# A change to a kernel

A Trainium2 kernel in raw Bass. Each change is traced through the code before it is run; then its result is given, and at the end why.

## The inputs

From the reference program:

~~~python
D_MODEL = 2048
BATCH = 1
SEQ = 256
DEPTH = 1
CTX_LEN = 256
GRID_W = 64
HEAD_DIM = 128
DA_HEADS = 8
DA_HALF = HEAD_DIM // 2
MLA_HEADS = 8
MLA_NOPE = 128
MLA_ROPE = 64
MLA_V = 128
Q_RANK = 384
KV_RANK = 256
ROPE_DIM = 64
ROPE_BASE = 10000.0
D_FF = 5632
CONV_W = 3
N_MOD = 6
EPS = 1e-6
Q_BLOCK = 128
DA_WIDTH = DA_HEADS * HEAD_DIM
MLA_WIDTH = MLA_HEADS * MLA_V
MIX_WIDTH = DA_WIDTH + MLA_WIDTH
MLA_QK = MLA_NOPE + MLA_ROPE
IN_WIDTH = 3 * DA_WIDTH + Q_RANK + KV_RANK + MLA_ROPE
DA_SCALE = 1.0 / math.sqrt(DA_HALF)
MLA_SCALE = 1.0 / math.sqrt(MLA_QK)
DEPTH_2 = 2
DN_QK_HEADS = 8
DN_V_HEADS = 16
DN_DK = 128
DN_DV = 128
DN_CONV = 4
DN_CHUNK = 64
SW_HEADS = 8
SW_PATTERNS = ((128, 1), (512, 4), (2048, 16))
SW_GROUPS = 3
SW_BLOCK = 128
ROPE_THETA = 500000.0
ROPE_DIM_2 = HEAD_DIM // 4
SC_WIDTH = 3072
SC_CONV = 3
A_Q = DN_QK_HEADS * DN_DK
A_K = DN_QK_HEADS * DN_DK
A_V = DN_V_HEADS * DN_DV
A_Z = A_V
B_Q = SW_GROUPS * SW_HEADS * HEAD_DIM
B_Z = B_V
def setup_inputs(seed=0):
    out = dict(first_inputs(seed))
    for name, value in second_inputs(seed + 1).items():
        if name != "x":
            out[name + "_2"] = value
    return out
def setup_inputs(seed=0):
    import zlib
    import numpy as np
    out = dict(_drawn_inputs(seed))
    spreads = {}
    factors = {'norm1_w': 4.827,
     'q_norm_w': 8.0,
     'kv_norm_w': 8.0,
     'lambda_q1': 4.41,
     'lambda_q2': 64.0,
     'lambda_k2': 3.883,
     'subln_w': 3.724,
     'conv_b': 8.0,
     'norm2_w': 4.902}
    for name, (base, spread) in spreads.items():
        noise = np.random.default_rng([zlib.crc32(name.encode()), seed]).standard_normal(out[name].shape)
        drawn = base * np.exp(spread * noise) if base else spread * noise
        out[name] = __import__('jax').numpy.asarray(drawn.astype(out[name].dtype))
    for name, factor in factors.items():
        out[name] = (out[name] * factor).astype(out[name].dtype)
    return out
~~~

## The kernel

This version passes the check below. Parts that the changes do not touch are left out, as marked.

~~~python
import math
from contextlib import ExitStack
import numpy as np
import concourse.bass as bass
from concourse import mybir
F32 = mybir.dt.float32
F32R = mybir.dt.float32r
ALU = mybir.AluOpType
ACT = mybir.ActivationFunctionType
AX = mybir.AxisListType.X
P = 128
SEQ = 256
TILES = SEQ // P
D = 2048
KT = D // P
# ... lines 16 to 18 left out
RING = 4
EPS = 1e-6
HEADS = 8
# ... lines 22 to 51 left out
MIX_KT = 24
# ... lines 53 to 56 left out
ADA_COLS = D // CHUNK
# ... lines 58 to 67 left out
class Count:
    def __init__(self, engine, sem):
        self.engine, self.sem, self.n, self.loop_at = engine, sem, 0, None
    def begin(self, i, first, per_turn):
        self.loop_at = (i, first, per_turn, self.n)
    def end(self, last):
        i, first, per_turn, start = self.loop_at
# ... lines 75 to 88 left out
        self.p0, self.c0 = pieces, accs
# ... lines 90 to 94 left out
def build_program(nc, A, out):
    with ExitStack() as ctx:
        sems = {}
        def sem(name):
            if name not in sems:
                sems[name] = ctx.enter_context(nc.semaphore(name))
            return sems[name]
# ... lines 102 to 111 left out
        def region(start, end):
            pos = [start]
            def put(name, shape, dt=F32):
                t = place(name, shape, dt, at=pos[0])
                pos[0] += (int(np.prod(shape[1:])) * 4 + 31) // 32 * 32
                assert pos[0] <= end, (name, pos[0] - end)
                return t
            return put
        raw = [place(f"raw{s}", [P, GROUP, CHUNK]) for s in range(RING)]
        w_hi = [place(f"w_hi{s}", [P, GROUP, CHUNK], F32R) for s in range(RING)]
        w_lo = [place(f"w_lo{s}", [P, GROUP, CHUNK], F32R) for s in range(RING)]
        A0 = top[0]
        a_hi = place("a_hi", [P, KT, SEQ], F32R)
        a_lo = place("a_lo", [P, KT, SEQ], F32R)
        B0 = top[0]
        b_hi = place("b_hi", [P, MIX_KT, SEQ], F32R)
        b_lo = place("b_lo", [P, MIX_KT, SEQ], F32R)
# ... lines 129 to 141 left out
        condf = place("condf", [P, KT, 2])
# ... lines 143 to 146 left out
        C = {}
# ... lines 148 to 151 left out
        m1 = col[:, pos:pos + 2 * KT].rearrange("p (k j) -> p k j", j=2)
        sh1 = col[:, pos + 2 * KT:pos + 4 * KT].rearrange("p (k j) -> p k j", j=2)
        pos += 4 * KT
# ... lines 155 to 168 left out
        layer("wo", A["w_o"][0], 4, KT, 4)
        layer("up0", A["w_up"][0], 12, KT, 4)
        layer("down0", A["w_down"][0], 4, 24, 8, k0=0)
        layer("up1", A["w_up"][0], 10, KT, 4)
        layer("down1", A["w_down"][0], 4, 20, 8, k0=24)
        hyb = A["hyb_w_in_2"][0]
        for name, chunks in HYBRID:
            layer(name, hyb, chunks, KT, 4)
        layer("hout", A["hyb_w_out_2"][0], 4, 24, 8)
        layer("scin", A["sc_w_in_2"][0], 4 * SC_W // CHUNK, KT, 4)
# ... lines 179 to 181 left out
        MOD = dram("mod_rows", (2, ADA_COLS, CHUNK))
# ... lines 183 to 194 left out
        def load_piece(sp, L, p, kt, n_k, c_at, ncols=CHUNK, i=None, step=0):
            s = p % RING
            if p >= N_PROJ + RING or i is not None:
                sp.wait_ge(sem("lo_done"), at(p - RING + 1, i, step))
# ... lines 199 to 202 left out
        def load_chunk(sp, L, n, c_at, ncols=CHUNK, i=None, step=0, skip=0):
# ... lines 204 to 206 left out
        def split_hi(act, L, n, g, ncols=CHUNK, i=None, step=0):
            p, n_k = L.p0 + n * L.per + g, L.groups[g][1]
            s = p % RING
            act.wait_ge(sem(f"landed{s}"), at(16 * (p // RING + 1 - LAND0[s]), i, step * 16 // RING))
            act.wait_ge(sem("piece_used"), at(p - RING + 1, i, step))
            nc.scalar.activation(w_hi[s][:, 0:n_k, 0:ncols], raw[s][:, 0:n_k, 0:ncols], ACT.Copy
                                 ).then_inc(sem("hi_done"), 1)
        def split_lo(dve, L, n, g, ncols=CHUNK, i=None, step=0):
            p, n_k = L.p0 + n * L.per + g, L.groups[g][1]
            s = p % RING
# ... lines 217 to 220 left out
        def split_chunk(split, eng, L, n, ncols=CHUNK, i=None, step=0, hooks={}, skip=0):
            for g in range(L.per):
                if g in hooks:
                    hooks[g]()
                if g >= skip:
                    split(eng, L, n, g, ncols, i, step)
            if "end" in hooks:
                hooks["end"]()
# ... lines 229 to 233 left out
        def matmul_chunk(pe, L, n, c, acts, ncols=CHUNK, i=None, step=0, cstep=0, hooks={}, by_tile=False):
            for j in range(len(acts)):
                wait_acc_free(pe, c + j, i, cstep)
            tail = L.per - RING if by_tile else L.per
            for g, (kt0, n_k) in enumerate(L.groups[:tail]):
                if g in hooks:
                    hooks[g]()
                p = L.p0 + n * L.per + g
                s = p % RING
                pe.wait_ge(sem("lo_done"), at(p + 1, i, step))
                for k in range(n_k):
                    kt = kt0 + k
                    for j, (hi, lo) in enumerate(acts):
                        for t in range(TILES):
                            o = ps[:, acc_pair(c + j) + t, 0:ncols]
                            h, l = hi(kt, t), lo(kt, t)
                            nc.tensor.matmul(o, h, w_hi[s][:, k, 0:ncols], start=kt == 0, stop=False)
                            nc.tensor.matmul(o, h, w_lo[s][:, k, 0:ncols], start=False, stop=False)
                            last = nc.tensor.matmul(o, l, w_hi[s][:, k, 0:ncols], start=False,
                                                    stop=kt == L.groups[-1][0] + L.groups[-1][1] - 1)
                last.then_inc(sem("piece_used"), 1)
            if by_tile:
                hi, lo = acts[0]
                for t in range(TILES):
                    for g, (kt0, n_k) in enumerate(L.groups[tail:]):
                        p = L.p0 + n * L.per + tail + g
                        s = p % RING
                        pe.wait_ge(sem("lo_done"), p + 1)
                        for kt in range(kt0, kt0 + n_k):
                            o = ps[:, acc_pair(c) + t, 0:ncols]
                            h, l, k = hi(kt, t), lo(kt, t), kt - kt0
                            nc.tensor.matmul(o, h, w_hi[s][:, k, 0:ncols], start=kt == 0, stop=False)
                            nc.tensor.matmul(o, h, w_lo[s][:, k, 0:ncols], start=False, stop=False)
                            last = nc.tensor.matmul(o, l, w_hi[s][:, k, 0:ncols], start=False,
                                                    stop=kt == L.groups[-1][0] + L.groups[-1][1] - 1)
                        if t == 1:
                            last.then_inc(sem("piece_used"), 1)
                    if t == 0:
                        last.then_inc(sem("tile_done"), 1)
# ... lines 273 to 280 stand in the diff
            eng.wait_ge(sem("piece_used"), at(L.p0 + (n + 1) * L.per, i, step))
        def tile_of(buf, first=0):
            return lambda kt, t: buf[:, first + kt, t * P:(t + 1) * P]
        RAW_PROJ = 2
        LAND0 = [N_PROJ // RING - N_PROJ // RAW_PROJ] * RAW_PROJ + [N_PROJ // RING] * (RING - RAW_PROJ)
        N_FIRST = N_ADA * RING
        ADA_RING = 5
        LATE_ORDER = tuple(part * ADA_COLS + c for part in (3, 4, 2) for c in range(ADA_COLS))
        N_LATE = len(LATE_ORDER)
        UNITS = KT // 2
# ... lines 291 to 295 left out
        W0 = base + RING * GROUP * CHUNK * 4
        PIECE_BYTES = GROUP * CHUNK * 4
        BH, BL = B0 + KT * SEQ * 4, B0 + (MIX_KT + KT) * SEQ * 4
# ... lines 299 to 304 left out
        condr = put_l("condr", [P, KT, 2])
# ... lines 306 to 308 left out
        z_x = place("z_x", [P, KT, SEQ], at=A0 + KT * SEQ * 4)
        z_c = place("z_c", [P, KT, SEQ], at=B0 + MIX_KT * SEQ * 4)
        def ada_load(sp, n):
            if n >= ADA_RING:
                sp.wait_ge(sem("ada_used"), n - ADA_RING + 1)
            sp.dma_start(ada_ring[n % ADA_RING][:], A["pack_ada"][ADA_ORDER[n // RING], n % RING]
# ... lines 315 to 333 left out
        def ada_first(pe, n):
            M, g = n // RING, n % RING
# ... lines 336 to 341 left out
            for k in range(GROUP):
                last = nc.tensor.matmul(ps[32 * k:32 * k + 2, 4 + M % 2, :], condf[:, g * GROUP + k, :],
                                        ada_ring[n % ADA_RING][:, k, :], start=g == 0, stop=g == RING - 1)
# ... lines 345 to 354 left out
        def ada_copy(dve, M):
            dve.wait_ge(sem("ada_used"), RING * (M + 1))
# ... lines 357 to 359 left out
        def ada_out(dve, chain, M):
            part, c = divmod(ADA_ORDER[M], ADA_COLS)
# ... lines 362 to 396 left out
        def h_split(j):
            of_ctx, kt = z_place(j)
            return (b_hi if of_ctx else a_hi)[:, kt:kt + 2, :], (b_lo if of_ctx else a_lo)[:, kt:kt + 2, :]
        def h_form(dve, j):
            of_ctx, kt = z_place(j)
            dve.wait_ge(sem("z_done"), j + 1)
            if j >= 2:
                dve.wait_ge(sem("flip_lo"), j - 1)
# ... lines 405 to 408 left out
        def h_low(dve, j):
            hi, lo = h_split(j)
            dve.wait_ge(sem("flip_hi"), j + 1)
            nc.vector.tensor_tensor(lo, tmp_f(j), hi.bitcast(F32), ALU.subtract).then_inc(sem("flip_lo"), 1)
# ... lines 413 to 415 left out
        def ada_pe(pe):
# ... lines 417 to 419 left out
            for n in range(N_FIRST):
# ... lines 421 to 424 left out
                if n % RING == 0 and n:
                    ada_total(pe, n // RING - 1)
# ... lines 427 to 432 left out
        def ada_act(act):
# ... lines 434 to 449 left out
            for j in range(11, KT):
# ... lines 451 to 463 left out
        def x_again(sp):
            sp.wait_ge(sem("flip_t"), KT)
            for t in range(TILES):
                sp.dma_start(X[:, t, :], A["x"][0, t * P:(t + 1) * P, :]).then_inc(sem("x_in"), 16)
        def ada_dve(dve, chain):
# ... lines 469 to 507 left out
            forms(12, KT)
        NORMS = ("n1", "n1c", "n2", "n3", "fn", "n4", "ln")
        SQUARES = {"n2": 8, "n3": 16, "n4": 8, "ln": 8}
        X_PARTS = {"n2": 2, "n3": 7, "n4": 2, "ln": 3}
        DIAGS = ("n1", "n1c", "n2", "n3", "n4")
        FLIPS = {"h": KT, "lat": 7, "mix": KT // 2, "n2": KT // 2, "n3": KT // 2,
                 "mix2": MIX_KT // 2, "n4": KT // 2}
        FLIP_BANKS = {"mix": 4, "n3": 2, "mix2": 2, "n4": 2}
        def flips_before(name):
            return sum(list(FLIPS.values())[:list(FLIPS).index(name)])
        def copies_before(name):
            return sum(FLIPS[k] for k in list(FLIPS)[:list(FLIPS).index(name)] if k not in FLIP_BANKS)
        def wait_rms(eng, name):
            eng.wait_ge(sem("norm_rms"), NORMS.index(name) + 1)
        def wait_diag(eng, name):
            eng.wait_ge(sem("norm_diag"), DIAGS.index(name) + 1)
        def wait_flipped(eng, name):
            eng.wait_ge(sem("flip_lo"), flips_before(name) + FLIPS[name])
        def squares_until(name, k):
            return TILES * 2 + sum(list(SQUARES.values())[:list(SQUARES).index(name)]) + k
        def x_part_until(name, k):
            return sum(list(X_PARTS.values())[:list(X_PARTS).index(name)]) + k
# ... lines 530 to 536 left out
        def x_squares(act, name, L, n, tiles=range(TILES)):
            c = L.c0 + n
            for t in tiles:
                if n == 3 and t == 0:
                    act.wait_ge(sem("x_part"), x_part_until(name, 1))
                else:
                    act.wait_ge(sem(f"acc_free{c % 2}"), c // 2 + 1)
                square_part(act, name, x_cols(n, t), n, t, 2 * n + t)
        def sum_parts(dve, name, s_at, squares, group=0):
            dve.wait_ge(sem("norm_ss"), squares_until(name, squares))
            nc.vector.reduce_sum(stat[:, s_at:s_at + TILES], part[:, 8 * group:8 * group + 8].rearrange("p (t n) -> p t n", t=TILES),
                                 AX).then_inc(sem("x_part"), 1)
# ... lines 549 to 554 left out
        def norm_stats_act(act, name, srcs, n_ch, s_at):
            for t, src in enumerate(srcs):
                nc.scalar.activation(sq_scratch(n_ch), src, ACT.Square, accum_out=stat[:, s_at + t:s_at + t + 1]
                                     ).then_inc(sem("norm_ss"), 1)
                act.wait_ge(sem("norm_ss"), TILES * NORMS.index(name) + t + 1)
# ... lines 560 to 564 left out
        def norm_diag_dve(dve, name, n, s_at, chain, diag=diag):
            wait_rms(dve, name)
            chain.done(nc.vector.reciprocal(stat[:, s_at:s_at + n], stat[:, s_at:s_at + n]))
            for t in range(n):
                last = nc.vector.tensor_scalar(diag[:, t, :], ident[:], stat[:, s_at + t:s_at + t + 1], None, ALU.mult)
            last.then_inc(sem("norm_diag"), 1)
        def flip_bank(name, j):
            return 6 if name == "mix2" and j < 2 else 4 + j % FLIP_BANKS.get(name, 2)
# ... lines 573 to 578 stand in the diff
                pe.wait_ge(sem("flip_lo"), flips_before(name) + 1)
            elif j >= n_banks:
                pe.wait_ge(sem("flip_f"), copies_before(name) + j - 1)
            for k in range(2):
                for t in range(TILES):
                    last = flip(ps[:, flip_bank(name, j), (k * TILES + t) * P:(k * TILES + t + 1) * P], src(2 * j + k, t), right(t))
            last.then_inc(sem("flip_t"), 1)
        def norm_factor_dve(dve, name, s_at, chain):
# ... lines 587 to 597 left out
        EARLY_HI = {2: {7: (0, 1)}, 3: {3: (2, 3), "end": (4, 5)}}
        EARLY_LO = {2: {7: (0, 1)}, 3: {4: (2, 3), "end": (4, 5)}}
# ... lines 600 to 605 left out
        def early_lo(dve, name, first, n):
            return {g: (lambda pairs=pairs: flip_lo(dve, name, pairs, c_of("norm_w_2", first), a_hi, a_lo))
                    for g, pairs in EARLY_LO.get(n, {}).items()}
        def x_hooks(pe, name, before, L):
            def ready(g):
# ... lines 611 to 613 left out
                pe.wait_ge(sem("flip_lo"), flips_before(name) + (kt + n_k + 1) // 2)
# ... lines 615 to 619 left out
        def flip_hooks(pe, L, name, src, right, first_wait, ready=None, first=0):
# ... lines 621 to 631 left out
            def before(g):
# ... lines 633 to 635 left out
                pe.wait_ge(sem("flip_lo"), flips_before(name) + pairs_for(g))
            return {g: (lambda g=g: before(g)) for g in range(L.per)}
        def flip_dve(dve, name, n_pairs, scale, shift, hi, lo, hooks={}):
            m = flips_before(name)
            def low(j):
                dve.wait_ge(sem("flip_hi"), m + j + 1)
                nc.vector.tensor_tensor(lo[:, 2 * j:2 * j + 2, :], tmp_f(j), hi[:, 2 * j:2 * j + 2, :].bitcast(F32),
                                        ALU.subtract).then_inc(sem("flip_lo"), 1)
            for j in range(n_pairs):
# ... lines 645 to 647 left out
                if j >= 2:
                    dve.wait_ge(sem("flip_lo"), m + j - 1)
# ... lines 650 to 663 left out
        def flip_hi(act, name, pairs, scale, hi):
            for j in pairs:
                act.wait_ge(sem("flip_t"), flips_before(name) + j + 1)
                for k in [slice(0, 2)] if name in ("mix", "mix2") else [slice(0, 1), slice(1, 2)]:
# ... lines 668 to 670 left out
        def flip_lo(dve, name, pairs, scale, hi, lo):
            for j in pairs:
                dve.wait_ge(sem("flip_hi"), flips_before(name) + j + 1)
                for k in [slice(0, 2)] if name in ("mix", "mix2") else [slice(0, 1), slice(1, 2)]:
                    kt = slice(2 * j + k.start, 2 * j + k.stop)
                    last = nc.vector.scalar_tensor_tensor(lo[:, kt, :], flipped_pair(name, j)[:, k, :], scale(kt.start),
                                                          hi[:, kt, :].bitcast(F32), ALU.mult, ALU.subtract)
                last.then_inc(sem("flip_lo"), 1)
# ... lines 679 to 684 left out
        mix_scale = lambda kt: C["subln_w"] if kt < HEADS else 1.0
        mix2_scale = lambda kt: C["dn_norm_w_2"] if kt < DN_V else 1.0
        def c_of(name, first=0):
# ... lines 688 to 703 left out
        GROUPS = {"in": k_groups(KT, 4), "lat_q": k_groups(KT, 4), "lat_kv": k_groups(KT, 4), "uk": [(0, KV_RANK // P)],
# ... lines 705 to 743 left out
        def proj_sp(sp):
# ... lines 745 to 747 left out
            for p in range(3, N_PROJ):
                if p + RAW_PROJ < N_PROJ:
                    proj_load(sp, p + RAW_PROJ)
                if p in ATT_FIRST:
                    att_first_sp(sp, ATT_FIRST.index(p))
# ... lines 753 to 761 left out
        def proj_hi(act, p):
            _, n_k, ncols = piece(p)
            s = p % RING
            if p == 2:
                act.wait_ge(sem("flip_t"), KT)
# ... lines 767 to 769 left out
            if p >= RING:
                act.wait_ge(sem("piece_used"), p - RING + 1)
            nc.scalar.activation(w_hi[s][:, 0:n_k, 0:ncols], raw[p % RAW_PROJ][:, 0:n_k, 0:ncols], ACT.Copy
                                 ).then_inc(sem("hi_done"), 1)
        def proj_lo(dve, p):
            _, n_k, ncols = piece(p)
            s = p % RING
            if p == 2:
                dve.wait_ge(sem("flip_t"), KT)
# ... lines 779 to 854 left out
        def lat_low(dve, m):
            dve.wait_ge(sem("flip_hi"), LAT0 + m + 1)
            nc.vector.tensor_tensor(lat_lo[m][:], lat_f[m % 2][:], lat_hi[m][:].bitcast(F32), ALU.subtract
                                    ).then_inc(sem("flip_lo"), 1)
        def lat_evict(dve, ms):
            for k, m in enumerate(ms):
                _, name, r = lat_source(m, 0)
                dve.wait_ge(sem("flip_t"), LAT0 + ms[-1] + 1)
                if m >= 2:
                    dve.wait_ge(sem("flip_lo"), LAT0 + m - 1)
# ... lines 865 to 899 left out
        def late_total(pe, M):
            pe.wait_ge(sem("late_used"), UNITS * (M + 1))
            part, c = divmod(LATE_ORDER[M], ADA_COLS)
            if part == 2:
                last = nc.tensor.matmul(ps[0:CT, 7, :], sel4[:, c, :], run[M % 2][:], start=c == 0, stop=c == ADA_COLS - 1)
# ... lines 905 to 910 left out
        def late_out(dve, chain, M):
            part, c = divmod(LATE_ORDER[M], ADA_COLS)
            kt = slice(c * CT, (c + 1) * CT)
            if part == 2 and c < ADA_COLS - 1:
# ... lines 915 to 922 left out
            if part == 4 and c == ADA_COLS - 1:
                dve.wait_ge(sem("cols_out"), N_ADA + M + 1)
                chain.done(nc.vector.scalar_tensor_tensor(C["m2"], C["s2"], 1.0, C["norm2_w"], ALU.add, ALU.mult))
        def gate_out(dve, which, bank):
            dve.wait_ge(sem("gate_b_in"), 16 * (which + 1))
            nc.vector.tensor_tensor(gate_rows[which][0:CT, :], ps[0:CT, bank, :], gate_bias[which][0:CT, :],
                                    ALU.add).then_inc(sem("gate_row"), 1)
        def late_store(act, which):
            act.wait_ge(sem("gate_row"), which + 1)
            act.dma_start(MOD[which], gate_rows[which][0:CT, :]).then_inc(sem("mod_stored"), 16)
        def proj_dve(dve, chain):
            dve.wait_ge(sem("flip_lo"), KT)
# ... lines 935 to 951 left out
        def tile_list(tiles, first, k0=0):
            return lambda kt, t: tiles[first + kt][:, t * P:(t + 1) * P]
        def proj_acts(kind):
# ... lines 955 to 958 left out
            return [(tile_of(a_hi), tile_of(a_lo)), (tile_of(b_hi), tile_of(b_lo))]
        def proj_piece(pe, p, steps=None):
# ... lines 961 to 965 left out
            if steps is None or 0 in steps:
# ... lines 967 to 974 left out
                if j in (K0, QL):
                    pe.wait_ge(sem("flip_lo"), 4 * (g + 1))
                if kind in SHORT:
                    pe.wait_ge(sem("flip_lo"), LAT0 + 7)
                pe.wait_ge(sem("lo_done"), p + 1)
            s = p % RING
# ... lines 981 to 1022 left out
        WO = layers["wo"]
# ... lines 1024 to 1029 left out
        def att_load_qk(eng, h, i=None):
            par = h % 2
            if h < HEADS:
                w = head_col(h, i, HD)
                w = w if i is None else eng.snap(w)
                srcs = (PROJ[SEQ:2 * SEQ, bass.ds(w, HD)], PROJ[:, OFF_K:][:, bass.ds(w, HD)])
                dsts = (q_in[par][:, :, 0:HD], k_in[par][:])
            else:
                wq, wk = head_col(h - HEADS, i, NOPE + ROPE), head_col(h - HEADS, i, NOPE + VD)
                if i is not None:
                    wq, wk = eng.snap(wq), eng.snap(wk)
                srcs = (PQ[:, bass.ds(wq, NOPE + ROPE)], PKV[:, bass.ds(wk, NOPE)])
                dsts = (q_in[par][:], k_in[par][:])
            for d, s_ in zip(dsts, srcs):
                eng.dma_start(d, tok(s_)).then_inc(sem(f"at_qk_in{par}"), 16)
        def att_load_v(sp, h, i=None):
            if h < HEADS:
                w = head_col(h, i, HD)
                src = PROJ[:, OFF_V:][:, bass.ds(w if i is None else sp.snap(w), HD)]
            else:
                w = head_col(h - HEADS, i, NOPE + VD)
                src = PKV[:, NOPE:][:, bass.ds(w if i is None else sp.snap(w), VD)]
            if h >= 2:
# ... lines 1053 to 1059 stand in the diff
                return raw[kt % RING][:].rearrange("p k n -> p (k n)")
            return g2_row[kt % 2][:]
        def g2_load(sp, kt):
            if kt == 0:
                sp.wait_ge(sem("mod_stored"), 16)
            if kt == G2_ATT:
                sp.wait_ge(sem("at_kT"), 2 * HEADS)
                sp.wait_ge(sem("at_roped"), 2 * HEADS)
            if kt >= G2_ATT + 2:
                sp.wait_ge(sem("late_used"), N_UNITS + kt - 1)
            elif RING <= kt < G2_ATT:
                sp.wait_ge(sem("late_used"), N_UNITS + kt - RING + 1)
            sp.dma_start(g2_slot(kt), A["w_ada"][0][kt * P:(kt + 1) * P, 5 * D:6 * D]).then_inc(sem(f"late_in{kt % RING}"), 16)
        def g2_add(dve, kt, c):
            cols = slice(c * CHUNK, (c + 1) * CHUNK)
            w, cs, acc = g2_slot(kt)[:, cols], condf[:, kt, 0:1], g2_run[:, cols]
            if c == 0:
                dve.wait_ge(sem(f"late_in{kt % RING}"), 16 * (N_UNITS // RING + kt // RING + 1))
                if kt:
                    dve.wait_ge(sem("late_used"), N_UNITS + kt)
            if kt == 0:
                last = nc.vector.tensor_scalar(acc, w, cs, None, ALU.mult)
            else:
                last = nc.vector.scalar_tensor_tensor(acc, w, cs, acc, ALU.mult, ALU.add)
            if c == ADA_COLS - 1:
                last.then_inc(sem("late_used"), 1)
        def g2_total(pe):
            pe.wait_ge(sem("late_used"), N_UNITS + KT)
            for c in range(ADA_COLS):
                last = nc.tensor.matmul(ps[0:CT, 5, :], sel4[:, c, :], g2_run[:, c * CHUNK:(c + 1) * CHUNK], start=c == 0,
                                        stop=c == ADA_COLS - 1)
# ... lines 1091 to 1106 left out
        def all_stored(eng):
            eng.wait_ge(sem("stored_x"), 16 * X_STORED[-1])
            eng.wait_ge(sem("stored_c"), 16 * C_STORED[-1])
        def att_sp(sp):
# ... lines 1111 to 1113 left out
            for kt in range(4):
                g2_load(sp, kt)
            gate_bias_load(sp, 1)
            x_again(sp)
            loaded = RING
            for h in range(2, 2 * HEADS):
# ... lines 1120 to 1122 left out
                while loaded < G2_ATT and loaded < g2_rows(2 * h - 2) + RING:
                    g2_load(sp, loaded)
                    loaded += 1
            for kt in range(loaded, G2_ATT):
                g2_load(sp, kt)
            for g, (kt, n_k) in enumerate(WO.groups):
                sp.wait_ge(sem("late_used"), N_UNITS + G2_ATT - RING + g + 1)
                load_piece(sp, WO, WO.p0 + g, kt, n_k, 0)
            for kt in range(G2_ATT, G2_ATT + 2):
                g2_load(sp, kt)
        def rotate(chain, name, parts, i=None):
# ... lines 1134 to 1151 left out
        def att_rope(pool, chain, h, i=None):
# ... lines 1153 to 1240 left out
        def over_heads(eng, emit, chain=None, per=0):
            for first in (0, HEADS):
                emit(first)
                with eng.Fori(0, 3) as i:
# ... lines 1245 to 1248 left out
                    if chain:
                        chain.end(3)
                emit(first + 7)
        def att_pe(pe):
# ... lines 1253 to 1255 left out
            pe.wait_ge(sem("gate_row"), 1)
# ... lines 1257 to 1326 left out
        def att_max(dve, chain, u, i=None):
# ... lines 1328 to 1335 left out
        def att_weights(dve, chain, u, i=None):
# ... lines 1337 to 1348 left out
                dve.wait_ge(sem("at_wflip"), ev2(u - 1, i))
            nc.vector.scalar_tensor_tensor(wt[par][:], ex[par][:, 1, :], mx[par][:, 7:8], ex[par][:, 0, :], ALU.mult, ALU.add
                                           ).then_inc(sem("at_w"), 1)
        def att_out(dve, u, i=None):
            h, t = u // 2, u % 2
# ... lines 1354 to 1360 stand in the diff
        def g2_adds(dve, u):
            first = sum(G2_ADDS[:u])
            for n in range(first, first + G2_ADDS[u]):
                g2_add(dve, n // ADA_COLS, n % ADA_COLS)
        def lambda_dve(dve, chain):
# ... lines 1366 to 1421 left out
        def residual(dve, chain, L, n, m, scaled=False):
            c = L.c0 + n
            chunk_done(dve, L, n)
            dve.wait_ge(sem(f"gate_in{m % 2}"), 16 * (m // 2 + 1))
            g = gate[m % 2][:].unsqueeze(1).to_broadcast([P, TILES, CHUNK])
            nc.vector.tensor_tensor(gated[:], ps[:, acc_pair(c):acc_pair(c) + 2, :], g, ALU.mult
                                    ).then_inc(sem("res_mul"), 1)
            dve.wait_ge(sem("res_mul"), m + 1)
            if m == 0:
                dve.wait_ge(sem("x_in"), 16 * 2 * TILES)
            cols = slice(n * CHUNK, (n + 1) * CHUNK)
            nc.vector.tensor_tensor(X[:, :, cols], X[:, :, cols], gated[:], ALU.add
                                    ).then_inc(sem(f"acc_free{c % 2}"), 1)
            if scaled:
                dve.wait_ge(sem(f"acc_free{c % 2}"), c // 2 + 1)
                scale_part(dve, n, slice(0, TILES))
        def residual_tile(dve, chain, L, m, t, scaled=False):
            n = 3
            c = L.c0 + n
            tile_done(dve, L, n, t)
            if t == 0:
                dve.wait_ge(sem(f"gate_in{m % 2}"), 16 * (m // 2 + 1))
                chain.done(nc.vector.tensor_tensor(gated[:, t], ps[:, acc_pair(c) + t, :], gate[m % 2][:], ALU.mult))
            else:
                nc.vector.tensor_tensor(gated[:, t], ps[:, acc_pair(c) + t, :], gate[m % 2][:], ALU.mult
                                        ).then_inc(sem("res_mul"), 1)
                dve.wait_ge(sem("res_mul"), m + 1)
            last = nc.vector.tensor_tensor(x_cols(n, t), x_cols(n, t), gated[:, t], ALU.add)
            if t == 1:
                last.then_inc(sem(f"acc_free{c % 2}"), 1)
                if scaled:
                    dve.wait_ge(sem(f"acc_free{c % 2}"), c // 2 + 1)
            elif scaled:
                chain.done(last)
            else:
                last.then_inc(sem("x_part"), 1)
            if scaled:
                scale_part(dve, n, slice(t, t + 1))
        fw_g = [place(f"fw_g{i}", [P, D // 2], at=b + 4 * SEQ * 4) for i, b in enumerate((BH, BL))]
        xg = stg[1]
        def scale_sp(sp):
            chunk_done(sp, DOWN[0], 3)
# ... lines 1464 to 1483 left out
        def plain_squares(act, n):
            c = DOWN[1].c0 + n
# ... lines 1486 to 1488 left out
        mix = (tile_of(b_hi), tile_of(b_lo))
        hx = (tile_of(a_hi), tile_of(a_lo))
        def wo_sp(sp):
            sp.wait_ge(sem("at_dve"), 3)
            for n in range(4):
# ... lines 1494 to 1504 stand in the diff
                split(eng, L, 0, g, w)
        def wo_act(act):
            for n in range(4):
                hooks = {"end": lambda: x_squares(act, "n2", WO, n - 1)} if n else {
                    "end": lambda: flip_hi(act, "mix", (4, 5), mix_scale, b_hi)}
                if n == 1:
                    hooks[1] = lambda: flip_hi(act, "mix", (6, 7), mix_scale, b_hi)
                split_chunk(split_hi, act, WO, n, skip=3 if n == 0 else 0, hooks=hooks)
# ... lines 1513 to 1525 stand in the diff
        for L in UP:
            assert L.c0 % 2 == 0
        ff = tmp[:].rearrange("p a (k s) -> p (a k) s", s=SEQ)
        def ff_pair(q, j):
            return j + (UP[0].chunks // 2 if q else 0)
# ... lines 1531 to 1559 left out
        def up_conv(dve, chain, q, j, i=None):
# ... lines 1561 to 1591 left out
        def up_hi(act, q, j, i=None):
            if j == 0 and i is None and q == 1:
                chunk_done(act, DOWN[0], 3)
            act.wait_ge(sem("ff_mul"), at(ff_pair(q, j) + 1, i, 1))
            nc.scalar.activation(b_tiles(b_hi, j, i), ff, ACT.Copy).then_inc(sem("ff_hi"), 1)
        def up_lo(dve, q, j, i=None):
            dve.wait_ge(sem("ff_hi"), at(ff_pair(q, j) + 1, i, 1))
            nc.vector.tensor_tensor(b_tiles(b_lo, j, i), ff, b_tiles(b_hi, j, i).bitcast(F32), ALU.subtract
                                    ).then_inc(sem("ff_lo"), 1)
        def up_pe(pe, q, hooks={}):
# ... lines 1602 to 1604 left out
            with pe.Fori(1, L.chunks // 2) as i:
                kw = dict(i=i, step=2 * L.per, cstep=2)
                matmul_chunk(pe, L, 0, L.c0, [hx], hooks={2: lambda: up_flip(pe, q, -2, i), "end": lambda: up_flip(pe, q, -1, i)}, **kw)
# ... lines 1608 to 1618 left out
        def up_dve(dve, chain, q, skip, first_hooks={}):
# ... lines 1620 to 1622 left out
            with dve.Fori(1, L.chunks // 2) as i:
                kw = dict(i=i, step=2 * L.per)
                chain.begin(i, 1, 2)
                split_chunk(split_lo, dve, L, 0, hooks={"end": lambda: up_conv(dve, chain, q, -1, i)}, **kw)
                split_chunk(split_lo, dve, L, 1, hooks={2: lambda: up_mul(dve, q, -1, i), "end": lambda: up_lo(dve, q, -1, i)}, **kw)
                chain.end(L.chunks // 2)
        def down_pe(pe, q):
            L, U = DOWN[q], UP[q]
# ... lines 1631 to 1637 left out
            for n in range(4):
                hooks = {first: own_inputs} if n == 0 else early_pe(pe, "n3", L, n) if q == 1 else {}
                matmul_chunk(pe, L, n, L.c0 + n, [mix], hooks=hooks, by_tile=q == 1 and n == 3)
        def down_act(act, q):
            L, U = DOWN[q], UP[q]
# ... lines 1643 to 1650 left out
        def down_dve(dve, chain, q):
            L, U = DOWN[q], UP[q]
# ... lines 1653 to 1655 left out
            for n in range(1, 4):
                split_chunk(split_lo, dve, L, n, hooks={3: lambda: residual(dve, chain, L, n - 1, 4 + 4 * q + n - 1, scaled=q == 1),
                                                        **(early_lo(dve, "n3", 0, n) if q == 1 else {})})
        def down_sp(sp, q):
            L = DOWN[q]
# ... lines 1661 to 1667 left out
        def final_sp(sp):
            chunk_done(sp, DOWN[1], 3)
# ... lines 1670 to 1680 left out
        CV, GT, HO = (layers[n] for n in ("conv0", "gates", "hout"))
        SI, SO = layers["scin"], layers["scout"]
        HYB = [(layers[name], n) for name, chunks in HYBRID for n in range(chunks)]
        HYB_NAMES = [name for name, chunks in HYBRID for n in range(chunks)]
        S_GT = HYB_NAMES.index("gates")
# ... lines 1686 to 1704 left out
        def wait_stored(eng, s):
            for par in range(2):
                eng.wait_ge(sem(f"hy_stored{par}"), stored_by(par, s))
# ... lines 1708 to 1782 left out
        def cv_flip(pe, s):
            n = CONV_AT.index(s)
            freed, count = acc_freed(s)
            pe.wait_ge(freed, count)
# ... lines 1787 to 1816 left out
        def cv_silu(act, s):
            act.wait_ge(sem("cv_conv"), CONV_AT.index(s) + 1)
# ... lines 1819 to 1828 left out
        def cv_out(dve, s):
            dve.wait_ge(sem("cv_back"), CONV_AT.index(s) + 1)
# ... lines 1831 to 1844 left out
        def raw_store(act, s):
# ... lines 1846 to 1850 left out
            freed, count = acc_freed(s)
# ... lines 1852 to 1855 left out
            act.wait_ge(freed, count)
# ... lines 1857 to 1984 left out
            nc.scalar.activation(G["sp"][:], G["t0"][:], ACT.Ln, bias=1.0).then_inc(sem("g_act"), 1)
# ... lines 1986 to 2047 left out
            chain.done(nc.vector.scalar_tensor_tensor(G["sp"][:], G["z"][:], 0.0, G["sp"][:], ALU.max, ALU.add))
# ... lines 2049 to 2279 left out
        def joint_sp(sp):
            sp.wait_ge(sem("piece_used"), HO.p0 - 2)
# ... lines 2282 to 2286 left out
            sp.wait_ge(sem("piece_used"), HO.p0 - 1)
            sp.dma_start(sw_mask[:], A["const_sw_mask"]).then_inc(sem("sw_mask_in"), 16)
            sp.wait_ge(sem("piece_used"), HO.p0)
# ... lines 2290 to 2309 left out
        def dl_scale(pool, h):
# ... lines 2311 to 2323 left out
            if h == 2:
                pool.wait_ge(sem("piece_used"), HO.p0)
# ... lines 2326 to 2474 left out
        def joint_pe(pe):
            for fill in FIRST_FILLS[2:4]:
                fill_pe(pe, fill)
            for s in (N_HYB - 2, N_HYB - 1):
                freed, count = acc_freed(s)
                pe.wait_ge(freed, count)
# ... lines 2481 to 2620 left out
        def sw_mask_max(dve, chain, u, between=lambda: None):
# ... lines 2622 to 2651 left out
        def joint_dve(dve, chain):
# ... lines 2653 to 2655 left out
            for s in range(SLOTS):
# ... lines 2657 to 2659 left out
                if s == 0:
                    dve.wait_ge(sem("piece_used"), HO.p0)
# ... lines 2662 to 2718 left out
        def plain_pe(pe, L, skip_wait=None):
            for n in range(4):
                hooks = skip_wait if n == 0 and skip_wait else early_pe(pe, "n4", L, n) if L is HO else {}
                matmul_chunk(pe, L, n, L.c0 + n, [mix], hooks=hooks, by_tile=n == 3)
        def plain_sp(sp, L, skip=0):
# ... lines 2724 to 2730 left out
        def plain_act(act, L, skip, norm, hooks={}):
# ... lines 2732 to 2739 left out
        def plain_dve(dve, L, skip, hooks={}):
# ... lines 2741 to 2790 left out
        def sc_flip(pe, i, first=False):
# ... lines 2792 to 2808 left out
        def sc_hi(act, i):
            act.wait_ge(sem("sc_mul"), i)
            nc.scalar.activation(b_hi[:, bass.ds(i * CT - CT, CT), :], ff, ACT.Copy).then_inc(sem("sc_hi"), 1)
        def sc_lo(dve, i):
            dve.wait_ge(sem("sc_hi"), i)
            nc.vector.tensor_tensor(b_lo[:, bass.ds(i * CT - CT, CT), :], ff, b_hi[:, bass.ds(i * CT - CT, CT), :].bitcast(F32),
# ... lines 2815 to 2826 left out
        def sc_dve(dve, chain):
            def turn(i, first_skip=0):
                kw = dict(i=i, step=SB)
                split_chunk(split_lo, dve, SI, 0, skip=first_skip, hooks={} if i is None else {"end": lambda: sc_bz(dve, i)}, **kw)
# ... lines 2831 to 2837 left out
            with dve.Fori(1, N_SC) as i:
                chain.begin(i, 1, 3)
                turn(i)
                chain.end(N_SC)
# ... lines 2842 to 2857 left out
        def sc_last_pe(pe):
# ... lines 2859 to 2862 left out
            first = next(g for g, (kt, n) in enumerate(SO.groups) if kt + n > (N_SC - 1) * CT)
            plain_pe(pe, SO, {first: own_inputs})
# ... lines 2865 to 2876 left out
        def last_dve(dve, chain):
            for t in range(TILES):
                plain_residual_tile(dve, SO, t)
# ... lines 2880 to 2882 left out
                dve.wait_ge(sem("norm_rms"), NORMS.index("ln") + 1 + t)
# ... lines 2884 to 2892 left out
        def _(sp):
# ... lines 2894 to 2907 left out
            plain_sp(sp, HO, RING)
            sc_sp(sp)
            plain_sp(sp, SO)
# ... lines 2911 to 2920 left out
        def _(act):
            ada_act(act)
            proj_act(act)
            att_act(act)
            for g in range(3):
                presplit(split_hi, act, WO, g, g + 1)
# ... lines 2927 to 2934 stand in the diff
            act.wait_ge(sem("mod_stored"), 32)
            up_act(act, 0, 3)
            down_act(act, 0)
            up_act(act, 1, 0)
            down_act(act, 1)
# ... lines 2940 to 2948 left out
            plain_act(act, HO, 3, "n4", mix2_hi(act))
            x_squares(act, "n4", HO, 3, [0])
            presplit(split_hi, act, SI)
            x_squares(act, "n4", HO, 3, [1])
# ... lines 2953 to 2955 left out
            plain_act(act, SO, 0, "ln", {3: lambda: sc_z(act, N_SC), 4: lambda: sc_hi(act, N_SC)})
            for t in range(TILES):
                x_squares(act, "ln", SO, 3, [t])
                root_act(act, "ln", 2 + t, 18 + t, 1)
        @block.vector
        def _(dve):
            chain = Count(dve, sem("dve_chain"))
            ada_dve(dve, chain)
            proj_dve(dve, chain)
            att_dve(dve, chain)
            for g in range(3):
                presplit(split_lo, dve, WO, g, g + 1)
# ... lines 2968 to 2980 stand in the diff
            up_dve(dve, chain, 1, 0, first_hooks={3: lambda: residual(dve, chain, DOWN[0], 3, 7)})
            chain.done(nc.vector.tensor_tensor(C["norm_w_2"][:, 0:KT], C["norm_w_2"][:, 0:KT], C["final_w"], ALU.mult))
            down_dve(dve, chain, 1)
            residual_tile(dve, chain, DOWN[1], 11, 0, scaled=True)
            presplit(split_lo, dve, CV, 0, 1)
            residual_tile(dve, chain, DOWN[1], 11, 1, scaled=True)
            sum_parts(dve, "n3", 14, 14)
            norm_factor_dve(dve, "n3", 14, chain)
            presplit(split_lo, dve, CV, 1)
            sum_parts(dve, "n3", 12, 16, 1)
            flip_lo(dve, "n3", LATE_PAIRS, c_of("norm_w_2"), a_hi, a_lo)
            hyb_dve(dve, chain)
            joint_dve(dve, chain)
            plain_dve(dve, HO, 3, mix2_lo(dve))
            plain_residual_tile(dve, HO, 0)
            presplit(split_lo, dve, SI, 0, 1)
            plain_residual_tile(dve, HO, 1)
            sum_parts(dve, "n4", 16, 8)
            norm_factor_dve(dve, "n4", 16, chain)
            presplit(split_lo, dve, SI, 1)
            flip_lo(dve, "n4", LATE_PAIRS, c_of("norm_w_2", 16), a_hi, a_lo)
            sc_dve(dve, chain)
            plain_dve(dve, SO, 0, {3: lambda: (sc_bz(dve, N_SC), sc_conv(dve, chain, N_SC)), 4: lambda: sc_lo(dve, N_SC)})
            last_dve(dve, chain)
        @block.tensor
        def _(pe):
# ... lines 3007 to 3009 left out
            wo_pe(pe, flip_hooks(pe, WO, "mix", lambda kt, t: o_all[:, t, kt * P:(kt + 1) * P], lambda t: ident[:],
                                 lambda: (pe.wait_ge(sem("at_dve"), 4), pe.wait_ge(sem("at_o"), 4 * HEADS))))
            up_pe(pe, 0, flip_hooks(pe, UP[0], "n2", x_at, lambda t: diag[:, t, :], lambda: wait_diag(pe, "n2")))
# ... lines 3013 to 3015 left out
            hyb_pe(pe, x_hooks(pe, "n3", DOWN[1], CV))
            joint_pe(pe)
            plain_pe(pe, HO, mix2_hooks(pe))
            sc_pe(pe, x_hooks(pe, "n4", HO, SI))
# ... lines 3020 to 3050 left out
def packed(inputs):
# ... lines 3052 to 3058 left out
    ada = np.asarray(inputs["w_ada"])[0].reshape(RING, GROUP, P, N_MOD * D // CHUNK, CHUNK).transpose(3, 0, 2, 1, 4)
# ... lines 3060 to 3073 left out
~~~

## The check

Each version is built for the chip and then run in the instruction-level simulator with its race detector on. The run must end, and the outputs must be finite and agree with the reference within bounds. A version can fail by a data race, a semaphore race, a deadlock, NaN or inf, wrong values, a read of memory that it has not written, or a refusal by the build. The simulator fills memory that was never written with NaN and refuses most reads of bytes that still belong to an earlier tile.

## Change 1, to the kernel above

~~~diff
--- before.py
+++ after.py
@@ -273,8 +273,8 @@
             if "end" in hooks:
                 hooks["end"]()
         def tile_done(eng, L, n, t):
-            if t == 0 and L is not WO:
-                eng.wait_ge(sem("tile_done"), 1 + (DOWN[1], HO, SO).index(L))
+            if t == 0:
+                eng.wait_ge(sem("tile_done"), 1 + (WO, DOWN[1], HO, SO).index(L))
             else:
                 chunk_done(eng, L, n)
         def chunk_done(eng, L, n, i=None, step=0):
@@ -573,6 +573,8 @@
         def flip_pair(pe, name, src, right, j):
             n_banks = FLIP_BANKS[name] if name in FLIP_BANKS else 2
             flip = nc.tensor.transpose if name != "n2" else (lambda o, x, r: nc.tensor.matmul(o, x, r, start=True, stop=True))
+            if name == "n2" and j == 1:
+                pe.wait_ge(sem("gate_row"), 2)
             if j >= n_banks and name in FLIP_BANKS:
                 pe.wait_ge(sem("flip_lo"), flips_before(name) + j - n_banks + 1)
             elif name == "mix2" and j == 1:
@@ -1053,7 +1055,8 @@
                 sp.wait_ge(sem("at_pv"), ev2(2 * (h - 1), i))
             sp.dma_start(v_in[h % 2][:], tok(src)).then_inc(sem(f"at_v_in{h % 2}"), 16)
         g2_run = put_a("g2_run", [P, D])
-        G2_ATT = KT // 2
+        G2_ATT = RING
+        G2_WO = (KT - G2_ATT) // 4
         g2_row = [place(f"g2_row{i}", [P, D], at=b) for i, b in enumerate((BH, BL))]
         def g2_slot(kt):
             if kt < G2_ATT:
@@ -1354,7 +1357,7 @@
             dve.wait_ge(sem("at_pv"), ev2(u + 1, i))
             dst = o_all[:, t, bass.ds(head_col(h, i, HD), HD)]
             nc.vector.tensor_scalar(dst, ps[:, 7, 0:HD], mx[t][:, 6:7], None, ALU.mult).then_inc(sem("at_o"), 1)
-        G2_ADDS = [0] * (2 * HEADS) + [2] * (2 * HEADS)
+        G2_ADDS = [0] * (2 * HEADS) + [2] * HEADS + [0] * HEADS
         assert sum(G2_ADDS) == ADA_COLS * G2_ATT
         def g2_rows(u):
             return sum(G2_ADDS[:u + 1]) // ADA_COLS
@@ -1494,11 +1497,13 @@
                 gate_load(sp, n, 0, n)
                 for g, (kt, n_k) in enumerate(WO.groups if n else ()):
                     load_piece(sp, WO, WO.p0 + n * WO.per + g, kt, n_k, n * CHUNK)
-                    if g % 2:
-                        g2_load(sp, G2_ATT + 2 * n + g // 2)
+                    if g:
+                        g2_load(sp, G2_ATT + G2_WO * n + g - 1)
+                if n == 0:
+                    g2_load(sp, G2_ATT + 2)
         def wo_pe(pe, hooks):
             for n in range(4):
-                matmul_chunk(pe, WO, n, WO.c0 + n, [mix], hooks=hooks if n == 0 else {})
+                matmul_chunk(pe, WO, n, WO.c0 + n, [mix], hooks=hooks if n == 0 else {}, by_tile=n == 3)
             g2_total(pe)
         def presplit(split, eng, L, first=0, n=3, w=CHUNK):
             for g in range(first, n):
@@ -1513,13 +1518,13 @@
             root_table(act, 0)
         def wo_dve(dve, chain):
             for n in range(4):
-                def adds(first, count=2):
+                def adds(first, count=G2_WO):
                     for a in range(first, first + count):
-                        g2_add(dve, G2_ATT + 2 * n + a // ADA_COLS, a % ADA_COLS)
-                hooks = {1: lambda: adds(0), 2: lambda: adds(2), 3: lambda: (residual(dve, chain, WO, n - 1, n - 1), adds(4)),
-                         "end": lambda: adds(6)} if n else {
+                        g2_add(dve, G2_ATT + G2_WO * n + a // ADA_COLS, a % ADA_COLS)
+                hooks = {1: lambda: adds(0), 2: lambda: adds(3), 3: lambda: (residual(dve, chain, WO, n - 1, n - 1), adds(6)),
+                         "end": lambda: adds(9)} if n else {
                     "end": lambda: (flip_lo(dve, "mix", (4, 5), mix_scale, b_hi, b_lo), adds(0, 4),
-                                    flip_lo(dve, "mix", (6, 7), mix_scale, b_hi, b_lo), adds(4, 4))}
+                                    flip_lo(dve, "mix", (6, 7), mix_scale, b_hi, b_lo), adds(4, 8))}
                 split_chunk(split_lo, dve, WO, n, hooks=hooks, skip=3 if n == 0 else 0)
         UP = [layers["up0"], layers["up1"]]
         DOWN = [layers["down0"], layers["down1"]]
@@ -2927,8 +2932,9 @@
                 if g < 2:
                     flip_hi(act, "mix", (2 * g, 2 * g + 1), mix_scale, b_hi)
             wo_act(act)
+            x_squares(act, "n2", WO, 3, [0])
             presplit(split_hi, act, UP[0])
-            x_squares(act, "n2", WO, 3)
+            x_squares(act, "n2", WO, 3, [1])
             root_act(act, "n2", 2, 10)
             late_store(act, 1)
             flip_act(act, "n2", KT // 2, a_hi)
@@ -2968,13 +2974,13 @@
                 if g < 2:
                     flip_lo(dve, "mix", (2 * g, 2 * g + 1), mix_scale, b_hi, b_lo)
             wo_dve(dve, chain)
+            residual_tile(dve, chain, WO, 3, 0)
             presplit(split_lo, dve, UP[0], 0, 2)
-            residual_tile(dve, chain, WO, 3, 0)
             residual_tile(dve, chain, WO, 3, 1)
+            sum_parts(dve, "n2", 10, 8)
+            norm_diag_dve(dve, "n2", TILES, 10, chain)
             dve.wait_ge(sem("msum"), N_ADA + N_LATE + 1)
             gate_out(dve, 1, 5)
-            sum_parts(dve, "n2", 10, 8)
-            norm_diag_dve(dve, "n2", TILES, 10, chain)
             flip_dve(dve, "n2", KT // 2, c_of("m2"), c_of("sh2"), a_hi, a_lo, {4: lambda: presplit(split_lo, dve, UP[0], 2)})
             up_dve(dve, chain, 0, 3)
             down_dve(dve, chain, 0)
~~~

### Trace

1. The hunks in order.
 - `tile_done`: WO joins the tuple, so semaphore `tile_done` counts WO 1, DOWN[1] 2, HO 3, SO 4.
 - `flip_pair`: PE waits `gate_row` 2 before pair 1 of "n2".
 - `G2_ATT` goes 8 → RING = 4, and `G2_WO` = (16−4)//4 = 3. This touches `raw`, `g2_row`, `late_in*` and `late_used`.
 - `G2_ADDS`: 2 per unit for units 16–23 only.
 - `wo_sp`: rows 6–15 are loaded here.
 - `wo_pe`: chunk 3 runs by tile.
 - `wo_dve`: twelve adds per chunk instead of eight.
 - ACT: the squares of chunk 3 are split around the UP[0] presplit.
 - DVE: `residual_tile` 0 moves before the presplit; `gate_out` moves after `norm_diag_dve`.

2. Does the by-tile path suit WO? `layer("wo", …, 4, KT, 4)` gives four pieces per chunk, so `tail = L.per - RING` = 0. The first loop is empty, and t = 0 then t = 1 each run over all four pieces. `start=kt == 0` opens each tile's bank once, and stop falls at kt 15. `piece_used` rises only at t = 1, four times, ending at p0+16. `tile_done` rises once, on the last t = 0 matmul. All four pieces must sit in the ring together, and RING = 4 holds them.

3. Can that order starve a partner? For chunk 3, ACT's `split_hi` waits `piece_used` p−3, at most p0+12 for piece p0+15, which chunk 2 supplies. Chunk 3's own increments gate only the UP[0] pieces. PE needs `lo_done` up to p0+16, all from `wo_dve`. No cycle arises.

4. DVE reads tile 0 while PE may still write tile 1. `residual_tile(…, 0)` reads `ps[:, acc_pair(c) + 0]`; PE then writes `acc_pair(c) + 1`, another bank. The Trainium skill's TensorE page says MATMULs start and complete in program order, so `tile_done` ≥ 1 covers every t = 0 write. Tile 1 uses `chunk_done` at p0+16. The later layers' indices each move by one, matching PE's program order WO, DOWN[1], HO, SO.

5. Row bookkeeping. In attention, `sum(G2_ADDS)` = 16 = 4·4, so the assert holds and rows 0–3 end at unit 23. In `wo_dve`, n = 0 covers a = 0–11, rows 4, 5, 6; n = 1 covers rows 7–9; n = 2 rows 10–12; n = 3 rows 13–15. Loads: 4 and 5 at the end of `att_sp`, 6 at n = 0, then `G2_ATT + G2_WO * n + g - 1` gives 7–9, 10–12, 13–15. Every row is loaded once and added once.

6. Buffers. Rows 0–3 go to `raw[0..3]` with no reuse among rows. The WO pieces follow them there and wait `late_used` N_UNITS + 0 + g + 1, which is row g finished. Rows from 4 use `g2_row[kt % 2]`; row 4 keeps the `at_kT` and `at_roped` waits because they are tied to `kt == G2_ATT`. Row kt ≥ 6 waits N_UNITS + kt − 1, so row kt−2 is finished. BH to the end of `b_hi` is 8·1024 = 8192 bytes, equal to D·4.

7. Can two DMAs on one `late_in` semaphore be confused? Row 4 shares `late_in0` with row 0; it is issued after the WO loads, whose waits reach N_UNITS + 4, so row 0 has been consumed. Row kt ≥ 6 waits past row kt−2, later than kt−4. N_UNITS is 12·8 = 96, a multiple of 4, so the thresholds in `g2_add` line up.

8. Does DVE block on row 6 in chunk 0? SP must pass `at_dve` 3, gate load 0, then `late_used` N+5. DVE's end hook is flips 4, 5, then row 4 (N+5), then flips 6, 7, then rows 5, 6. ACT's `flip_hi` of pairs 6, 7 stands behind `split_hi` of p0+4, whose load is behind row 6 on SP; row 6 needs only row 4, already added. `at_dve` is at least 4 earlier still, because the first mix flips on PE wait for it and DVE consumes those flips before `wo_dve`. The body of `gate_load` is left out; nothing printed makes load 0 depend on this hook.

9. Chunk 1. SP: p0+4, p0+5, row 7 (N+6), p0+6, row 8 (N+7), p0+7, row 9 (N+8); the pieces wait `lo_done` p0+1 to p0+4, all met in chunk 0. DVE before g = 1 takes row 7 columns 0–2, and row 5 is done. Before g = 2 it takes row 7 column 3 and row 8 columns 0–1, with row 6 done. Before g = 3 it takes row 8 columns 2–3 and row 9 column 0, with row 7 done. The end hook finishes row 9.

10. Chunk 2 (middle). Row 10 is behind p0+9, which waits `lo_done` p0+6; row 11 behind p0+10 (p0+7); row 12 behind p0+11 (p0+8, split at g = 0 of this chunk). All are met before the hook that needs them. Chunk 3 repeats this with +4, ending at row 15; `g2_total` then sees N_UNITS + 16.

11. Bank 5. Formerly `gate_out` came before `norm_diag` on DVE, so PE's diag wait covered the read of bank 5. Now diag comes first. `flip_bank("n2", j)` is 4 + j % 2: pair 0 writes bank 4, pair 1 bank 5. Before pair 1, `pe.wait_ge(sem("gate_row"), 2)` needs `gate_out(dve, 1, 5)` complete, since the increment rides on that read. Printed increments of `gate_row` are the two `gate_out` calls, so 2 is the second.

12. Could that wait lock? `gate_out` needs `msum` from `g2_total`, earlier on PE than `up_pe`. It also follows `sum_parts` and `norm_diag_dve`, which need ACT's squares and root. ACT issues `root_act` before `late_store(act, 1)`, the one that waits for `gate_row` 2. The chain runs one way.

13. The moved squares. ACT's tile 0 waits `x_part` 1; `x_part_until("n2", 1)` = 1, raised by `residual_tile` 0, with no presplit before it on DVE. ACT then splits three UP[0] pieces, needing `piece_used` up to p0+15. DVE's two presplits wait on that ACT work, and `residual_tile` 1 then raises `acc_free` for the last square. `sum_parts` still sees eight squares. `square_part`'s scratch is left out; HO prints the same three calls on ACT.

14. Weighing: the riskiest new access is PE's pair-1 flip into bank 5 while DVE reads the gate rows there, and the `gate_row` 2 wait closes it. Next is row 6 in chunk 0, closed by its N_UNITS + 5 threshold. No printed line leaves an access unordered or a wait unmet, so the forecast is a pass, with the omitted `gate_load` and `square_part` as the remaining doubt.

Verdict before the run: it passes the check (chance of passing: 87 in 100).

### Result

The version passed the check. It also gave the right result on a Trainium2 chip.

## Why change 1 passed

A near version deadlocked:

~~~text
DeadlockException: Deadlock detected!
simulate(): machine quiescent with 17 timeline(s) still parked — deadlock:
  Core 0: ACT waits for PE, PE waits for DVE, DVE waits for ACT.
  The program has branches, so an instruction said to be still to come may never run.
  Core 0: ACT is stuck at I-2911 (Activation, kernel.py:670): flip_t (Sem129) is 27 and must be >= 28. PE I-11301 (Matmult, kernel.py:586) would add 1, but comes 3 instructions after I-11298, where PE is stuck; 39 more instructions would add to it.
  Core 0: PE is stuck at I-11298 (Matmult, kernel.py:586): fl
~~~

From that version to this one:

~~~diff
--- before.py
+++ after.py
@@ -574,8 +574,8 @@
             n_banks = FLIP_BANKS[name] if name in FLIP_BANKS else 2
             flip = nc.tensor.transpose if name != "n2" else (lambda o, x, r: nc.tensor.matmul(o, x, r, start=True, stop=True))
+            if name == "n2" and j == 1:
+                pe.wait_ge(sem("gate_row"), 2)
             if j >= n_banks and name in FLIP_BANKS:
                 pe.wait_ge(sem("flip_lo"), flips_before(name) + j - n_banks + 1)
-            if name == "n2" and j == 1:
-                pe.wait_ge(sem("gate_row"), 2)
             elif name == "mix2" and j == 1:
                 pe.wait_ge(sem("flip_lo"), flips_before(name) + 1)
~~~

The change adds `if name == "n2" and j == 1: pe.wait_ge(sem("gate_row"), 2)` to `flip_pair`. PE's pair 1 then writes bank 5 only after DVE has read it in `gate_out(dve, 1, 5)`, which now follows `norm_diag_dve`.

It holds because the `if` stands ahead of the chain, leaving `if j >= n_banks and name in FLIP_BANKS` / `elif` / `elif` whole. In the near version it stood inside, so both `elif` arms joined the "n2" test. "mix" pair 4 (`n_banks` 4) then made its `flip_lo` wait and also reached `elif j >= n_banks`, waiting for `flip_f` at `copies_before("mix")` + 3 = 16 + 7 + 3 = 26. `copies_before` leaves out the names in `FLIP_BANKS`, so "mix" should add nothing to 23; the incrementing lines are not printed.

The message fits: `flip_t` is 27 = 23 + 4, so pairs 0–3 were flipped. ACT needs 28 for pair 4, and PE is stuck three instructions before that pair's increment. The 39 later increments are 3 + 8 + 8 + 12 + 8. The text breaks off at "fl", so `flip_f` is likely, not named. The deciding rule is the code's: an `elif` binds to the nearest preceding `if` at its own indentation.

The trace in hindsight. The forecast was right. Step 11 decided it with the `gate_row` wait for bank 5, but no step checked where that `if` sits in the chain, which is what sank the near version.

Step 3, "gate only the UP[0] pieces": chunk 3's last increment also releases `residual_tile` 1 through `chunk_done`. Step 10, "split at g = 0 of this chunk": the count p0+8 is met by piece p0+7, the last of chunk 1. Step 11, "the two `gate_out` calls": one call is printed. None alters the verdict.

Step 7's N_UNITS = 96, step 8's `gate_load` and step 13's `square_part` rested on left-out lines. The pass settles that `gate_load` and `square_part` broke nothing in the runs made, on simulator and chip; it does not show the value 96.

To carry over. When a wait with its own `if` is added beside an `if`/`elif` chain in a helper shared by several callers, check which `if` each later `elif` now belongs to, and run every caller's name and index through it.
